# A change to a kernel

A Trainium2 kernel in raw Bass. Each change is traced through the code before it is run; then its result is given, and at the end why.

## The inputs

From the reference program:

~~~python
D_MODEL = 1024
BATCH = 1
SEQ = 512
DEPTH = 2
DEC_BATCH = 8
DEC_SEQ = 4
PAST_LEN = 256
PAGE_SIZE = 128
N_AB = (DEPTH + 1) // 2
N_C = DEPTH // 2
D_A = D_MODEL // 2
H_B = 8
HEAD_DIM = (D_MODEL // 2) // H_B
D_B = H_B * HEAD_DIM
CONV_WIDTH = 31
D_IN_AB = 2 * D_A + 3 * D_B + H_B
D_MIX_AB = D_A + D_B
D_C = D_MODEL
H_C = 8
C_HD = D_C // H_C
CHUNK = 128
Q_BLOCK = 128
D_FF = 4 * D_MODEL
POOL_NUM = 5
POOL_DEN = 4
FORGET_BIAS_MEAN = 3.0
RMS_EPS = 1e-6
LN_EPS = 1e-5
ATTN_SCALE = HEAD_DIM ** -0.5
kernel_name = 'hybrid_conformer_fox_chunkmlp_step'
~~~

The reference program's inputs, by name, type and shape:

~~~text
x_prompt: float32 [1, 512, 1024]
x_sample: float32 [8, 4, 1024]
cache_k: float32 [1, 20, 128, 8, 64]
cache_v: float32 [1, 20, 128, 8, 64]
cache_logf: float32 [1, 20, 128, 8]
state_conv: float32 [1, 8, 30, 512]
page_table: int32 [8, 2]
norm_mix_g: float32 [2, 1024]
norm_ffn_g: float32 [2, 1024]
w_in_ab: float32 [1, 1024, 2568]
b_forget: float32 [1, 8]
q_norm_g: float32 [1, 64]
k_norm_g: float32 [1, 64]
conv_w: float32 [1, 31, 512]
conv_b: float32 [1, 512]
conv_ln_g: float32 [1, 512]
conv_ln_b: float32 [1, 512]
w_out_ab: float32 [1, 1024, 1024]
w_in_c: float32 [1, 1024, 2048]
sgu_ln_g: float32 [1, 1024]
sgu_ln_b: float32 [1, 1024]
w_spatial: float32 [1, 8, 128, 128]
b_spatial: float32 [1, 8, 128]
w_out_c: float32 [1, 1024, 1024]
w_ff_up: float32 [2, 1024, 4096]
w_ff_down: float32 [2, 4096, 1024]
~~~

## The kernel

This version passes the check below. Parts that the changes do not touch are left out, as marked.

~~~python
from contextlib import ExitStack
import concourse.bass as bass
from concourse import mybir
F32 = mybir.dt.float32
F32R = mybir.dt.float32r
BF16 = mybir.dt.bfloat16
I32 = mybir.dt.int32
# ... lines 8 to 14 stand in the diff
RMS_EPS = 1e-6
LN_EPS = 1e-5
INPUTS = ["x_prompt", "x_sample", "cache_k", "cache_v", "cache_logf", "state_conv", "page_table",
# ... lines 18 to 20 left out
def output_shapes(a):
    batch, seq, d = a["x_prompt"]
    nb, nq, _ = a["x_sample"]
    nab, _, _, heads, hd = a["cache_k"]
# ... lines 25 to 35 left out
        self.engine, self.sem, self.count = engine, sem, 0
# ... lines 37 to 40 left out
def build(nc, i, o):
    D = i["x_prompt"].shape[2]
    S = i["x_prompt"].shape[1]
    NB, NQ, _ = i["x_sample"].shape
    H, HD = i["cache_k"].shape[3:]
    PAGE = i["cache_k"].shape[2]
    PAGES = i["page_table"].shape[1]
    TAPS = i["conv_w"].shape[1]
    HIST = TAPS - 1
    DA = i["conv_w"].shape[2]
    FF = i["w_ff_up"].shape[2]
    NS = NB * NQ
    T = NS + S
    HALF = T // 2
    KT = D // P
    CT = DA // P
    QT = S // P
    TT = QT + 1
    CHUNKS = FF // D
    PAIRS = H // 2
    HQ = H * NQ
    NEWC = PAGES * PAGE
    KS = NEWC + NS
    assert (D, S, NS, H, HD, PAGE, PAGES) == (1024, 512, 32, 8, 64, 128, 2) and HQ == 32
    def tok(t):
        return (0, NS) if t == 0 else (NS + P * (t - 1), NS + P * t)
# ... lines 67 to 71 left out
    with ExitStack() as ctx:
        def sem(name):
            return ctx.enter_context(nc.semaphore(name))
        where = [nc.sbuf_base + (-nc.sbuf_base) % 64]
        def at(name, shape, dt, offset):
            return nc.alloc_sbuf_tensor_at(name, shape, dt, offset=offset)
# ... lines 78 to 82 left out
        def sb(name, shape, dt):
            n = 2 if dt == BF16 else 4
            for s in shape[1:]:
                n *= s
            return at(name, shape, dt, room(n))
        TB = T * 4
        xT = sb("xT", [P, KT, T], F32)
# ... lines 90 to 93 left out
        r_all = sb("r_all", [P, T], F32)
        zone_sq = room(3 * TB)
        zone_t = room(4 * TB)
        ident = sb("ident", [P, P], F32)
        tri = sb("tri", [P, P], F32)
        ones = sb("ones", [P, P], F32)
# ... lines 100 to 114 stand in the diff
        glu_new = sb("glu_new", [P, CT, NS], F32)
        zone_e = where[0]
        A_hi, A_lo = at("A_hi", [P, KT, T], F32R, reg1), at("A_lo", [P, KT, T], F32R, reg1 + KT * TB)
# ... lines 118 to 122 left out
        st_nat = at("st_nat", [P, 2, DA], F32, reg2 + TT * D * 4)
        rows = at("rows", [60, P], F32, reg2 + TT * D * 4 + 2 * DA * 4)
        cw_nat = at("cw_nat", [TAPS, DA], F32, reg2 + TT * D * 4 + 2 * DA * 4 + 512)
# ... lines 126 to 129 left out
        ssq = at("ssq", [P, T], F32, zone_sq)
        sq = at("sq", [P, 2, T], F32, zone_sq + TB)
# ... lines 132 to 139 left out
        zone_kT = where[0]
        kT = sb("kT", [P, H, T], F32)
        v_nat = sb("v_nat", [P, TT, H * HD], F32)
# ... lines 143 to 146 left out
        nat_buf = sb("nat_buf", [P, 3, 4, HD + 2], F32)
        zone_pt = where[0]
        lf_pg = at("lf_pg", [P, PAGES, NB, H], F32, spare)
# ... lines 150 to 155 stand in the diff
        self_q = at("self_q", [H * NB, 2, P], F32, reg1 + 5760)
        assert 6784 <= CT * TB
        kc_T = [at(f"kc_T{s}", [P, PAIRS, NEWC], F32, zone_glu + 4096 * s) for s in range(2)]
        v_pg = [at(f"v_pg{b}", [P, PAGES, H * HD], F32, (zone_kT if b < 4 else reg2) + (b % 4) * 2 * TB)
# ... lines 160 to 165 stand in the diff
        pt_sb = at("pt_sb", [1, NB * PAGES], I32, zone_pt + 8192 - 64 - 1536)
        assert zone_pt + 6656 <= nc.sbuf_usable_end
# ... lines 168 to 179 left out
        V_MIX, V_FFN, V_CB, V_CG, V_CL, V_SG, V_SB = [0, 8], [16, 24], 32, 36, 40, 44, 52
        ps = ctx.enter_context(nc.psum_tensor("ps", [P, 8, 512], F32))
        def result(s):
            return ps[:, 2 * s:2 * s + 2, 0:HALF]
        def glu_window(c):
            rows_ = glu_s[:, c, :, :]
            return bass.AP(rows_.tensor, rows_.offset, [list(rows_.ap[0]), [HIST + NQ, NB], [1, NQ], [1, TAPS]])
        def two(ap):
            return ap.rearrange("p (s c) -> p s c", s=2)
        raw_in = [sem(f"raw_in{s}") for s in range(2)]
        hi_done, lo_done, tile_done, evac_done = sem("hi_done"), sem("lo_done"), sem("tile_done"), sem("evac_done")
# ... lines 191 to 194 left out
        xh_done, xl_done, sq_done, ssq_done = sem("xh_done"), sem("xl_done"), sem("sq_done"), sem("ssq_done")
        stat_done, sqrt_done, r_done = sem("stat_done"), sem("sqrt_done"), sem("r_done")
        ah_done, al_done, cyh_done = sem("ah_done"), sem("al_done"), sem("cyh_done")
        consts, vec_in, vec_T, vec_ok = sem("consts"), sem("vec_in"), sem("vec_T"), sem("vec_ok")
        st_in, st_T, bc_in, wfg_in, wfg_ok = sem("st_in"), sem("st_T"), sem("bc_in"), sem("wfg_in"), sem("wfg_ok")
        x_in = [sem(f"x_in{g}") for g in range(4)]
        xc_done, prod_done, psum_red, bd_zero, prep_done, silu_done = (sem("xc_done"), sem("prod_done"), sem("psum_red"),
# ... lines 202 to 208 stand in the diff
        s_done, max_done, exp_done, p_ready, pT_done, pT_evac = (sem("s_done"), sem("max_done"), sem("exp_done"),
                                                                sem("p_ready"), sem("pT_done"), sem("pT_evac"))
        pv_done, mh_done, ml_done = sem("pv_done"), sem("mh_done"), sem("ml_done")
        pt_in, lf_in = sem("pt_in"), sem("lf_in")
        kpg_in = [sem(f"kpg_in{s}") for s in range(2)]
        vpg_in = [sem(f"vpg_in{b}") for b in range(NB)]
        kcT_done, kcT_evac, sc_done = sem("kcT_done"), sem("kcT_evac"), sem("sc_done")
# ... lines 216 to 221 stand in the diff
                                                    sem("w4_ok"), sem("bs_in"))
        g_done, vn_T, vn_ok, mix_done, mix_ok = sem("g_done"), sem("vn_T"), sem("vn_ok"), sem("mix_done"), sem("mix_ok")
# ... lines 224 to 228 left out
        w_in = i["w_in_ab"][0].rearrange("(k p) n -> p k n", p=P)
# ... lines 230 to 234 left out
        def _(sp):
            def load(b, even, lo, hi):
                if not (isinstance(b, int) and b < 2):
                    sp.wait_ge(lo_done, 2 * b - 2)
                for dst, src in (lo, hi):
                    sp.dma_start(w_raw[:, even, dst[0]:dst[1], dst[2]:dst[3]], src).then_inc(raw_in[even], 16)
            def by_rows(w, c0):
                return [((4 * s, 4 * s + 4, 0, 256), w[:, 4 * s:4 * s + 4, c0:c0 + 256]) for s in range(2)]
            for g in range(4):
                c0, c1 = 256 * g, 256 * g + 256
# ... lines 245 to 252 stand in the diff
            n_pool = i["cache_k"].shape[1]
            page = [sp.value_load(pt_sb[0:1, s:s + 1], min_val=0, max_val=n_pool - 1) for s in range(NB * PAGES)]
            lf_rows = i["cache_logf"][0].rearrange("n k h -> (n k) h")
            sp.wait_ge(st_T, 1)
            for b in range(NB):
                for g in range(PAGES):
                    sp.dma_start(lf_pg[:, g, b, :],
                                 lf_rows[bass.ds(page[PAGES * b + g] * PAGE, PAGE), :]).then_inc(lf_in, 16)
# ... lines 261 to 266 left out
            def gather(cache, slot, b, arrived):
                src = cache[0].rearrange("n k h d -> (n k) (h d)")
                for g in range(PAGES):
                    sp.dma_start(slot[:, g, :], src[bass.ds(page[PAGES * b + g] * PAGE, PAGE), :]).then_inc(arrived, 16)
# ... lines 271 to 309 left out
            for g, (c0, c1) in enumerate(((0, 512), (512, 768), (768, 1024))):
                sp.wait_ge(y_ok, c1 // P)
                sp.dma_start(o["y_prompt"][0].rearrange("(t p) d -> p t d", p=P)[:, :, c0:c1],
                             y_nat[:, 1:TT, c0:c1]).then_inc(stored, 16)
                sp.dma_start(o["y_sample"].rearrange("b q d -> (b q) d")[:, c0:c1],
                             y_nat[0:NS, 0, c0:c1]).then_inc(stored, 16)
            sp.wait_ge(stored, 6 * 16)
        @block.gpsimd
        def _(pool):
# ... lines 319 to 323 left out
            link = Chain(pool, pool_seq)
            def mask(ap, pattern, op, base, mult, fill):
                link(pool.affine_select(out=ap, in_=ap, compare_op=op, fill=fill, base=base,
                                        pattern=pattern, channel_multiplier=mult))
            link(pool.memset(ident[:, :], 0.0))
            mask(ident[:, :], [[-1, P]], ALU.not_equal, 0, 1, 1.0)
# ... lines 330 to 336 stand in the diff
            link(pool.memset(ident_b[:, :], 0.0))
            mask(ident_b[:, :], [[-1, P]], ALU.not_equal, 0, 1, 1.0)
            link(pool.memset(mask_b[:, :], 0.0))
            mask(mask_b[:, :], [[-1, P]], ALU.is_ge, 0, 1, NEG)
            link(pool.memset(maskT_b[:, :, :], 0.0))
            for g in range(2):
                m4 = maskT_b[:, g, :].rearrange("p (b h q) -> p b h q", b=4, h=H)
                mask(m4, [[-NQ, 4], [0, H], [0, NQ]], ALU.is_ge, -4 * NQ * g, 1, NEG)
                mask(m4, [[NQ, 4], [0, H], [1, NQ]], ALU.is_ge, 4 * NQ * g, -1, NEG)
            link(pool.memset(sel[:, :, :], 0.0))
# ... lines 347 to 352 stand in the diff
                for k in range(1, KT):
                    pool.wait_ge(sq_done, done + k + 1)
                    if k > 1:
# ... lines 356 to 365 stand in the diff
            link(pool.affine_select(out=lf_exp[:, :, :], in_=logf[0:NS, 0:1, :].broadcast_to([NS, NB, H]),
                                    compare_op=ALU.is_ge, fill=0.0, base=0, pattern=[[-NQ, NB], [0, H]],
                                    channel_multiplier=1))
            pool.affine_select(out=lf_exp[:, :, :], in_=lf_exp[:, :, :], compare_op=ALU.is_ge, fill=0.0,
                               base=NQ - 1, pattern=[[NQ, NB], [0, H]], channel_multiplier=-1).then_inc(lfe_ok, 1)
            for c in range(CT):
# ... lines 372 to 376 left out
                pool.tensor_tensor(prod[c % 2][:, :, :, :], window, taps, ALU.mult).then_inc(prod_done, 1)
            pool.wait_ge(glu_nat_ok, 2)
            for b in range(NB):
                pool.dma_start(o["conv_sample"][0, b, HIST - NQ:, :],
                               glu_nat[NQ * b:NQ * b + NQ, 0, :]).then_inc(glu_stored, 16)
            pool.dma_start(o["conv_prompt"][0, 0], glu_nat[0:HIST, 1, :]).then_inc(glu_stored, 16)
# ... lines 383 to 421 left out
        def _(pe):
            def tile(j, n, hi, lo, first_waits=None, k0=0, kn=KT):
                pe.wait_ge(lo_done, n + 1)
                pe.wait_ge(evac_done, ordinal(n) - 2)
                s = j % 2
                for k in range(KT):
                    if first_waits is not None:
                        first_waits(k)
                    for wt, mv, at_ in ((w_hi, hi, 0), (w_lo, hi, 1), (w_hi, lo, 2)):
                        for half in range(2):
                            mm = pe.matmul(ps[:, 2 * s + half, 0:HALF], wt[:, j % 4, k, :],
                                           mv[:, k, half * HALF:(half + 1) * HALF],
                                           start=(k == 0 and at_ == 0), stop=(k == KT - 1 and at_ == 2))
                mm.then_inc(tile_done, 1)
            def statistics(index):
                pe.wait_ge(ssq_done, (index + 1) * (KT - 1))
                for half in range(2):
# ... lines 439 to 451 stand in the diff
                    pe.wait_ge(xc_done, k - 1)
                for t in range(TT):
                    n, (c0, c1) = (NS if t == 0 else P), tok(t)
                    bank, off = (0, c0) if t < 3 else (1, c0 - tok(3)[0])
                    mm = pe.transpose(ps[:, 2 * (k % 2) + bank, off:off + n], x_nat[0:n, t, P * k:P * k + P],
                                      ident[0:n, 0:n])
                mm.then_inc(tile_done, 1)
            pe.wait_ge(st_in, 32)
            for g in range(2):
                for c in range(CT):
                    mm = pe.transpose(ps[:, 6 + g, 120 * c:120 * c + 4 * HIST], st_nat[0:4 * HIST, g, P * c:P * c + P],
                                      ident[0:4 * HIST, 0:4 * HIST])
# ... lines 464 to 478 stand in the diff
            for j in range(8):
                tile(j, N_GLU + j, A_hi, A_lo, xg_ready(0) if j == 0 else None)
                if j == 0:
                    pe.wait_ge(vec_ok, 4)
# ... lines 483 to 492 stand in the diff
                        for t in range(s + 1, QT):
                            mm = pe.matmul(ps[:, 5, H * t:H * t + H], ones[:, :], logf[:, H * (s + 1):H * (s + 2)],
                                           start=False, stop=(s == t - 1), skip_group_check=True)
                    mm.then_inc(fc_done, 1)
            def forget_sums():
                pe.wait_ge(lf_in, NB * PAGES * 16)
# ... lines 499 to 508 left out
                pe.matmul(f[:, NEWC:KS], lf1, ones[:, 0:NS], start=False, stop=True,
                          skip_group_check=True).then_inc(fs_done, 1)
            def turn_heads(m):
# ... lines 512 to 516 left out
                for h in range(4):
                    mm = pe.transpose(ps[0:HD + 2, 4 + m % 2, P * h:P * h + n], nat_buf[0:n, m % 3, h, :],
# ... lines 519 to 619 left out
            def sample_scores(b):
                g, b4 = b // 4, b % 4
                out = ps[:, g, :]
                if b4 == 0:
# ... lines 624 to 629 left out
                    for c0, c1 in ((0, 128), (128, 256), (256, KS)):
                        pe.matmul(out[:, c0:c1], self_q[:, g, :], ones_row[:, 0:c1 - c0], start=False, stop=False,
                                  skip_group_check=True)
                    pe.matmul(out[:, NEWC:KS], maskT_b[:, g, :], ident_b[0:NS, 0:NS], start=False, stop=False,
                              skip_group_check=True)
# ... lines 635 to 638 left out
                for p2 in range(PAIRS):
                    mm = pe.matmul(out[HQ * b4:HQ * b4 + HQ, 0:NEWC], q_bd[:, p2, b, :], kc_T[b % 2][:, p2, :],
                                   start=False, stop=(p2 == PAIRS - 1), skip_group_check=True)
                mm.then_inc(sc_done, 1)
            def turn_sample(g):
# ... lines 644 to 649 left out
                pe.transpose(out[0:NS, 2 * P:3 * P], prob_s[:, g, NEWC:KS], ident[:, :]).then_inc(spT_done, 1)
            def sample_new_values(g):
# ... lines 652 to 671 stand in the diff
                    turn_pages(b + 1)
                sample_scores(b)
# ... lines 674 to 676 left out
            for b in range(4):
                sample_values(b)
            turn_sample(1)
# ... lines 680 to 690 stand in the diff
            def turn_y(k):
                pe.wait_ge(evac_done, ordinal(N_END - 8 + k))
# ... lines 693 to 698 left out
                pe.transpose(ps[0:NS, 6 + k % 2, 0:P], xT[:, k, 0:NS], ident[:, :]).then_inc(yT_done, 1)
# ... lines 700 to 773 left out
        def _(act):
            link = Chain(act, act_seq)
            def split_hi(j, n, wait=None):
                b = j // 2
                act.wait_ge(raw_in[b % 2], 32 * (n // 4 + 1) if isinstance(n, int) else wait)
                act.activation(w_hi[:, j % 4], w_raw[:, b % 2, :, P * (j % 2):P * (j % 2) + P], ACT.Copy)\
                   .then_inc(hi_done, 1)
            def x_hi(k, gain, hi):
                act.activation(hi[:, k, :], xT[:, k, :], ACT.Copy, scale=vec[:, gain + k:gain + k + 1]).then_inc(xh_done, 1)
            def x_square(k, index):
                if k >= 3:
                    act.wait_ge(ssq_done, index * (KT - 1) + k - 2)
                dst = ssq[:, :] if k == 0 else sq[:, k % 2, :]
                act.activation(dst, xT[:, k, :], ACT.Square).then_inc(sq_done, 1)
# ... lines 788 to 796 left out
            for r0, src in ((V_MIX[0], i["norm_mix_g"].rearrange("l (k p) -> (l k) p", p=P)),
                            (V_FFN[0], i["norm_ffn_g"].rearrange("l (k p) -> (l k) p", p=P)),
                            (V_CB, col(i["conv_b"][0])), (V_CG, col(i["conv_ln_g"][0])),
                            (V_CL, col(i["conv_ln_b"][0])), (V_SG, col(i["sgu_ln_g"][0])),
# ... lines 801 to 813 stand in the diff
                act.activation(xT[:, k, c3:T], ps[:, 2 * (k % 2) + 1, 0:T - c3], ACT.Copy).then_inc(xc_done, 1)
                act.wait_ge(evac_done, k + 1)
# ... lines 816 to 829 stand in the diff
                act.wait_ge(evac_done, ordinal(n))
                if j % 2 == 1:
                    if j >= 3:
                        act.wait_ge(glu_done, j // 2)
                    act.activation(a_f[:, 0, :], t_f[:, 1, :], ACT.Sigmoid).then_inc(sig_done, 1)
# ... lines 835 to 843 stand in the diff
                act.wait_ge(nat_done, m + 1)
                src = ps[0:n, m % 4, 0:256]
                if blk < 4:
                    if m >= 2:
                        act.wait_ge(nat_ready, m - 1)
                    act.activation(nat_sq[0:n, m % 2, :], src, ACT.Square, scale=r_nat[0:n, t:t + 1]).then_inc(nat_sq_done, 1)
                    act.activation(nat_raw[0:n, m % 2, :], src, ACT.Copy, scale=r_nat[0:n, t:t + 1]).then_inc(nat_evac, 1)
                else:
                    act.activation(v_nat[0:n, t, 256 * (blk - 4):256 * (blk - 3)], src, ACT.Copy,
                                   scale=r_nat[0:n, t:t + 1]).then_inc(nat_evac, 1)
            def nat_root(m):
                n = NS if m % TT == 0 else P
                act.wait_ge(nat_rs, m + 1)
                act.activation(n_small[0:n, 2 + m % 2, :], n_small[0:n, m % 2, :], ACT.Sqrt, bias=eps[0:n, 0:1],
                               scale=1.0 / HD).then_inc(nat_sqrt, 1)
# ... lines 859 to 944 left out
            def sample_copy(g):
                act.wait_ge(spT_done, g + 1)
                act.activation(p_sT[:, g, 0:2, :], ps[:, 2, 0:2 * P].rearrange("p (a c) -> p a c", a=2), ACT.Copy)
                act.activation(p_sT[0:NS, g, 2, :], ps[0:NS, 2, 2 * P:3 * P], ACT.Copy).then_inc(spT_evac, 1)
            act.wait_ge(conv_done, CT * TAPS)
            act.wait_ge(glu_nT, 2)
            for b in range(NB):
                page_copy(b, 0)
                page_copy(b, 1)
                if b < CT:
                    act.wait_ge(cy_done, b + 1)
                    act.activation(c_f[:, b, :], c_f[:, b, :], ACT.Silu, bias=vec[:, V_CL + b:V_CL + b + 1],
                                   scale=vec[:, V_CG + b:V_CG + b + 1]).then_inc(silu_done, 1)
# ... lines 958 to 964 left out
            for c in range(CT):
# ... lines 966 to 978 stand in the diff
                round_x(j, V_FFN[0], 1, B_hi)
                split_hi(j, n + 4)
            def ffn_chunk(layer, c, last, after_first=None):
                n0, base = N_FF[layer] + 16 * c, FFA[layer] + 8 * c
                for j in range(16):
# ... lines 984 to 986 left out
                    act.wait_ge(evac_done, ordinal(n))
                    if j < 8:
# ... lines 989 to 991 left out
                        act.activation(A_hi[:, j, :], t_f[:, j % 2, :], ACT.Square).then_inc(ah_done, 1)
# ... lines 993 to 1059 left out
        def _(dve):
            link = Chain(dve, dve_seq)
            def evacuate_to(dst, s, r=True):
                return dve.tensor_tensor(two(dst), result(s), two(r_all[:, :]), ALU.mult)
            def split_lo(j, n):
                dve.wait_ge(hi_done, n + 1)
                dve.tensor_tensor(w_lo[:, j % 4, :, :], w_raw[:, (j // 2) % 2, :, P * (j % 2):P * (j % 2) + P],
                                  w_hi[:, j % 4, :, :].bitcast(F32), ALU.subtract).then_inc(lo_done, 1)
            def rest_x(k, gain, index, hi, lo):
                dve.wait_ge(xh_done, KT * index + k + 1)
                dve.scalar_tensor_tensor(out=lo[:, k, :], in0=xT[:, k, :], scalar=vec[:, gain + k:gain + k + 1],
                                         in1=hi[:, k, :].bitcast(F32), op0=ALU.mult, op1=ALU.subtract)\
                   .then_inc(xl_done, 1)
# ... lines 1073 to 1096 stand in the diff
            for g in range(2):
                for c in range(CT):
                    cp = dve.tensor_copy(glu_s[:, c, 4 * g:4 * g + 4, 0:HIST],
# ... lines 1100 to 1121 stand in the diff
                        dve.wait_ge(conv_done, u - 1)
                        dve.scalar_tensor_tensor(out=c_f[:, c, NS:T], in0=glu_p[:, c, tap:tap + S],
                                                 scalar=conv_wT[:, c, tap:tap + 1], in1=c_f[:, c, NS:T],
                                                 op0=ALU.mult, op1=ALU.add).then_inc(conv_done, 1)
# ... lines 1126 to 1133 left out
            for j in range(8):
# ... lines 1135 to 1140 left out
                evacuate_to(t_f[:, j % 2, :], j % 2).then_inc(evac_done, 1)
                split_lo(j + 3, n + 3)
                if j == 1:
# ... lines 1144 to 1149 stand in the diff
                    dve.tensor_tensor(glu_p[:, c, HIST:HIST + S], t_f[:, 0, NS:T], a_f[:, 0, NS:T], ALU.mult)
                    dve.tensor_tensor(glu_s[:, c, :, HIST:HIST + NQ],
                                      t_f[:, 0, 0:NS].rearrange("p (b q) -> p b q", b=NB),
                                      a_f[:, 0, 0:NS].rearrange("p (b q) -> p b q", b=NB), ALU.mult)
# ... lines 1154 to 1160 stand in the diff
                    dve.tensor_scalar(f_aug[:, 1, H:TT * H, 1], ps[:, 5, 0:QT * H], -1.0, None, ALU.mult)\
                       .then_inc(fc_ok, 1)
            def sums(m):
                n = NS if m % TT == 0 else P
                dve.wait_ge(nat_sq_done, m + 1)
                dve.tensor_reduce(n_small[0:n, m % 2, :], nat_sq[0:n, m % 2, :].rearrange("p (h d) -> p h d", h=4),
                                  AX_X, ALU.add).then_inc(nat_rs, 1)
# ... lines 1168 to 1231 left out
            for s in range(H * QT):
# ... lines 1233 to 1246 left out
                if s > LN_VAR + 3 and s - LN_VAR - 4 < CT:
                    c = s - LN_VAR - 4
                    dve.tensor_tensor(c_f[:, c, :], c_f[:, c, :], r_all[:, :], ALU.mult).then_inc(cy_done, 1)
            assert next_step[0] >= CT * TAPS
            share(H * QT - 1)
            for c in range(H * QT - LN_VAR - 4, CT):
                dve.tensor_tensor(c_f[:, c, :], c_f[:, c, :], r_all[:, :], ALU.mult).then_inc(cy_done, 1)
            pair_lo(PAIRS - 1)
            def sample_max(g):
                dve.wait_ge(sc_done, 4 * (g + 1))
                dve.tensor_reduce(mx[:, g:g + 1], ps[:, g, 0:KS], AX_X, ALU.max, negate=True).then_inc(smax_done, 1)
            def sample_share(g):
                dve.wait_ge(sexp_done, g + 1)
                link(dve.reciprocal(ri[:, g:g + 1], rs[:, g:g + 1]))
                dve.tensor_scalar(prob_s[:, g, :], prob_s[:, g, :], ri[:, g:g + 1], None, ALU.mult).then_inc(sp_ready, 1)
            for g in range(2):
                sample_max(g)
                sample_share(g)
# ... lines 1265 to 1273 stand in the diff
            for j in range(8):
                n = N_OUT + j
# ... lines 1276 to 1371 left out
~~~

## The check

Each version is built for the chip and then run in the instruction-level simulator with its race detector on. The run must end, and the outputs must be finite and agree with the reference within bounds. A version can fail by a data race, a semaphore race, a deadlock, NaN or inf, wrong values, a read of memory that it has not written, or a refusal by the build. The simulator fills memory that was never written with NaN and refuses most reads of bytes that still belong to an earlier tile. The race detector takes semaphore waits and drains, with what follows from them, as order. Queue order serves between TensorE's matmuls and transposes, except in the row-tile case below; on another engine it does not order a compute instruction's write after an earlier compute instruction's read, whatever the distance. It also counts as data races, when nothing orders them, two engines on one PSUM bank and 32-partition quadrant, reads included; two matmuls from different row tiles of one tiling mode into one bank and quadrant; and two Pool instructions in which different Q7 cores both read or both write the same 16 partitions, the cores being counted from each operand's start partition. A wait on an engine's compute instruction covers its earlier compute instructions. Most reads of SBUF or PSUM bytes last written under another tensor's name are refused, padding included.

## Change 1, to the kernel above

~~~diff
--- before.py
+++ after.py
@@ -8,7 +8,7 @@
 ACT = mybir.ActivationFunctionType
 ALU = mybir.AluOpType
 AX_X = mybir.AxisListType.X
-CONV_GLU, CONV_QK, CONV_V, CONV_ATT = 4, 2, 4, 2
+CONV_GLU, CONV_QK, CONV_V, CONV_ATT = 4, 2, 3, 3
 LN_MEAN, LN_VAR = 18, 23
 P = 128
 NEG = -1.0e30
@@ -100,15 +100,16 @@
         ident_b = sb("ident_b", [P, P], BF16)
         mask_b = sb("mask_b", [P, P], BF16)
         maskT_b = sb("maskT_b", [NS, 2, P], BF16)
+        head_is = sb("head_is", [P, H], F32)
+        heads = sb("heads", [P, 4, H], F32)
         sel = sb("sel", [H * NB, 2, P], F32)
         vec = sb("vec", [P, 60], F32)
         conv_wT = sb("conv_wT", [P, CT, 32], F32)
         qk_gain = sb("qk_gain", [P, 2, HD], F32)
-        bf_b = sb("bf_b", [P, H], F32)
+        bf_c = sb("bf_c", [H, 1], F32)
         eps = sb("eps", [P, 2], F32)
         r_nat = sb("r_nat", [P, TT], F32)
-        wfg = sb("wfg", [P, KT, H], F32)
-        f_small = sb("f_small", [P, 4, TT * H], F32)
+        f_small = sb("f_small", [P, TT * H], F32)
         f_aug = sb("f_aug", [P, 2, TT * H, 2], F32)
         n_small = sb("n_small", [P, 6, 4], F32)
         soft = sb("soft", [P, 4, 4], F32)
@@ -150,6 +151,10 @@
         lf_exp = at("lf_exp", [NS, NB, H], F32, spare + 512)
         spare += 768
         pT = [sb("pT0", [P, 1664], F32), at("pT1", [P, 1664], F32, spare)]
+        wf_raw = at("wf_raw", [P, KT, P], F32, zone_kT)
+        wf_hi = at("wf_hi", [P, KT, P], F32R, zone_kT + 4096)
+        wf_lo = at("wf_lo", [P, KT, P], F32R, zone_kT + 8192)
+        gate = at("gate", [H, 4, T], F32, zone_kT + 12288)
         q_bd = at("q_bd", [P, PAIRS, NB, HQ], F32, reg1)
         kn_T = at("kn_T", [P, PAIRS, NS], F32, reg1 + 4096)
         nf_T = at("nf_T", [H * NB, KS], F32, reg1 + 4608)
@@ -160,6 +165,7 @@
                 for b in range(NB)]
         prod = [at(f"prod{s}", [P, NB, NQ, TAPS], F32, spare + 4 * NS * TAPS * s) for s in range(2)]
         at_s = at("at_s", [P, PAIRS, NS], F32, zone_sq + 8 * KS)
+        own = at("own", [P, 2, H * HD], F32, zone_t)
         assert 768 + 8 * NS * TAPS <= CT * TB and 8 * KS + 512 <= 3 * TB
         p_sT = at("p_sT", [P, 2, 3, P], F32, zone_nb)
         glu_nat = at("glu_nat", [NS, 2, DA], F32, zone_pt)
@@ -202,7 +208,7 @@
                                                                    sem("bd_zero"), sem("prep_done"), sem("silu_done"))
         act_seq, dve_seq, pool_seq = sem("act_seq"), sem("dve_seq"), sem("pool_seq")
         natsq, rn_ms, rn_sqrt, rn_ok = sem("natsq"), sem("rn_ms"), sem("rn_sqrt"), sem("rn_ok")
-        fg_done, z_ok, ln_ok, logf_ok = sem("fg_done"), sem("z_ok"), sem("ln_ok"), sem("logf_ok")
+        logT_ok, log_T, fg_done, z_ok, ln_ok, logf_ok = sem("logT_ok"), sem("log_T"), sem("fg_done"), sem("z_ok"), sem("ln_ok"), sem("logf_ok")
         fc_done, fc_ok = sem("fc_done"), sem("fc_ok")
         sig_done, glu_done, conv_done = sem("sig_done"), sem("glu_done"), sem("conv_done")
         glu_nT, glu_nat_ok = sem("glu_nT"), sem("glu_nat_ok")
@@ -216,6 +222,7 @@
         fs_done, smp_ok, ss_done, smax_done, sexp_done, sp_ready = (sem("fs_done"), sem("smp_ok"), sem("ss_done"),
                                                                   sem("smax_done"), sem("sexp_done"), sem("sp_ready"))
         spT_done, spT_evac, spv_done = sem("spT_done"), sem("spT_evac"), sem("spv_done")
+        own_done, own_T, ats_ok = sem("own_done"), sem("own_T"), sem("ats_ok")
         cm_done, cx_done, cs_done, cv_done, cr_done, cy_done, cyo_done = (sem("cm_done"), sem("cx_done"), sem("cs_done"),
                                                                        sem("cv_done"), sem("cr_done"), sem("cy_done"), sem("cyo_done"))
         ws_in, ws_Tps, ws_ok, w4_ps, w4_ok, bs_in = (sem("ws_in"), sem("ws_Tps"), sem("ws_ok"), sem("w4_ps"),
@@ -245,8 +252,8 @@
                 sp.dma_start(x_nat[0:NS, 0, c0:c1], i["x_sample"].rearrange("b q d -> (b q) d")[:, c0:c1]).then_inc(x_in[g], 16)
                 sp.dma_start(x_nat[:, 1:TT, c0:c1],
                              i["x_prompt"][0].rearrange("(t p) d -> p t d", p=P)[:, :, c0:c1]).then_inc(x_in[g], 16)
-                if g < 2:
-                    load(g, g, *[((0, KT, P * s, P * s + P), w_in[:, :, DA * s + P * g:DA * s + P * g + P])
+                if g % 2 == 1:
+                    load(g // 2, g // 2, *[((0, KT, P * s, P * s + P), w_in[:, :, DA * s + P * (g // 2):DA * s + P * (g // 2) + P])
                                  for s in range(2)])
             sp.dma_start(pt_sb[:, :], i["page_table"].rearrange("(a b) g -> a (b g)", a=1)).then_inc(pt_in, 16)
             sp.wait_ge(pt_in, 16)
@@ -330,7 +337,15 @@
             link(pool.memset(ones[:, :], 1.0))
             link(pool.memset(eps[:, 0:1], RMS_EPS))
             link(pool.memset(eps[:, 1:2], LN_EPS))
+            link(pool.memset(wf_raw[:, :, :], 0.0))
             pool.memset(r_nat[:, :], 1.0).then_inc(consts, 1)
+            for g in range(2):
+                pool.dma_start(st_nat[0:4 * HIST, g, :],
+                               i["state_conv"][0, 4 * g:4 * g + 4].rearrange("b w c -> (b w) c")).then_inc(st_in, 16)
+            pool.dma_start(wf_raw[:, :, 0:H], w_in[:, :, 2 * DA + 3 * H * HD:]).then_inc(wfg_in, 16)
+            pool.dma_start(qk_gain[:, 0, :], i["q_norm_g"][0:1, :].broadcast_to([P, HD])).then_inc(bc_in, 16)
+            pool.dma_start(qk_gain[:, 1, :], i["k_norm_g"][0:1, :].broadcast_to([P, HD])).then_inc(bc_in, 16)
+            pool.dma_start(bf_c[:, :], i["b_forget"].rearrange("a h -> h a")).then_inc(bc_in, 16)
             link(pool.memset(tri[:, :], 1.0))
             mask(tri[:, :], [[1, P]], ALU.is_ge, 0, -1, 0.0)
             link(pool.memset(glu_p[:, :, 0:HIST], 0.0))
@@ -347,6 +362,11 @@
             for g in range(2):
                 mask(sel[:, g, :].rearrange("p (b h q) -> p b h q", b=4, h=H), [[-H, 4], [-1, H], [0, NQ]],
                      ALU.not_equal, -4 * H * g, 1, 1.0)
+            link(pool.memset(heads[:, :, :], 1.0))
+            mask(heads[:, :, :], [[-HQ, 4], [-NQ, H]], ALU.is_ge, 0, 1, 0.0)
+            mask(heads[:, :, :], [[HQ, 4], [NQ, H]], ALU.is_ge, NQ - 1, -1, 0.0)
+            link(pool.tensor_tensor(heads[:, 0:2, :], heads[:, 0:2, :], heads[:, 2:4, :], ALU.add))
+            link(pool.tensor_tensor(head_is[:, :], heads[:, 0, :], heads[:, 1, :], ALU.add))
             pool.memset(f_aug[:, :, :, :], 1.0).then_inc(consts, 1)
             def square_sums():
                 done = norm[0] * KT
@@ -356,10 +376,9 @@
                         pool.wait_ge(ssq_done, norm[0] * (KT - 1) + k - 1)
                     pool.tensor_tensor(ssq[:, :], ssq[:, :], sq[:, k % 2, :], ALU.add).then_inc(ssq_done, 1)
                 norm[0] += 1
-            norm = [0]
-            square_sums()
+            norm = [1]
             pool.wait_ge(logf_ok, 1)
-            logf = f_small[:, 3, :].rearrange("p (t h) -> p t h", h=H)
+            logf = f_small[:, :].rearrange("p (t h) -> p t h", h=H)
             store(o["logf_prompt"][0, 0].rearrange("(t p) h -> p t h", p=P), logf[:, 1:TT, :])
             store(o["logf_sample"][0].rearrange("b q h -> (b q) h"), logf[0:NS, 0, :])
             store(o["conv_sample"][0][:, 0:HIST - NQ, :], i["state_conv"][0][:, NQ:, :])
@@ -439,13 +458,16 @@
                     mm = pe.matmul(ps[:, 6 + half, 0:HALF], ones[:, :], ssq[:, half * HALF:(half + 1) * HALF],
                                    start=True, stop=True)
                 mm.then_inc(stat_done, 1)
+            def turn_vectors():
+                pe.wait_ge(vec_in, 8 * 16)
+                pe.transpose(ps[:, 4, 0:60], rows[:, :], ident[0:60, 0:60])
+                for c in range(CT):
+                    mm = pe.transpose(ps[:, 5, 32 * c:32 * c + TAPS], cw_nat[:, P * c:P * c + P], ident[0:TAPS, 0:TAPS])
+                mm.then_inc(vec_T, 1)
             pe.wait_ge(consts, 1)
-            pe.wait_ge(vec_in, 8 * 16)
-            pe.transpose(ps[:, 4, 0:60], rows[:, :], ident[0:60, 0:60])
-            for c in range(CT):
-                mm = pe.transpose(ps[:, 5, 32 * c:32 * c + TAPS], cw_nat[:, P * c:P * c + P], ident[0:TAPS, 0:TAPS])
-            mm.then_inc(vec_T, 1)
             for k in range(KT):
+                if k == 2:
+                    turn_vectors()
                 pe.wait_ge(x_in[k // 2], 32)
                 if k >= 2:
                     pe.wait_ge(evac_done, k - 1)
@@ -464,15 +486,19 @@
             mm.then_inc(st_T, 1)
             def forget_gates():
                 pe.wait_ge(vec_ok, 2)
-                pe.wait_ge(xc_done, KT)
-                pe.wait_ge(wfg_ok, 1)
-                pe.wait_ge(evac_done, KT)
+                pe.wait_ge(wfg_ok, 2)
+                for k in range(KT):
+                    for wt, mv, at_ in ((wf_hi, A_hi, 0), (wf_lo, A_hi, 1), (wf_hi, A_lo, 2)):
+                        for half in range(2):
+                            mm = pe.matmul(ps[:, 4 + half, 0:HALF], wt[:, k, :], mv[:, k, half * HALF:(half + 1) * HALF],
+                                           start=(k == 0 and at_ == 0), stop=(k == KT - 1 and at_ == 2))
+                mm.then_inc(fg_done, 1)
+            def turn_gates():
+                pe.wait_ge(logT_ok, 1)
                 for t in range(TT):
-                    c0 = 0 if t == 0 else tok(t)[0]
-                    for k in range(KT):
-                        mm = pe.matmul(ps[:, 4, H * t:H * t + H], xT[:, k, c0:c0 + P], wfg[:, k, :],
-                                       start=(k == 0), stop=(k == KT - 1))
-                mm.then_inc(fg_done, 1)
+                    c0, c1 = tok(t)
+                    mm = pe.transpose(ps[0:c1 - c0, 4, H * t:H * t + H], gate[:, 3, c0:c1], ident[0:H, 0:H])
+                mm.then_inc(log_T, 1)
             def xg_ready(index):
                 return lambda k: pe.wait_ge(xl_done, KT * index + k + 1)
             pe.wait_ge(xc_done, KT)
@@ -483,10 +509,12 @@
                     statistics(0)
                 if j == 1:
                     forget_gates()
-                if j == 4:
+                if j == 3:
+                    turn_gates()
+                if j == 5:
                     pe.wait_ge(logf_ok, 1)
                     pe.wait_ge(consts, 2)
-                    logf = f_small[:, 3, :]
+                    logf = f_small[:, :]
                     pe.matmul(ps[:, 5, 0:QT * H], tri[:, :], logf[:, H:TT * H], start=True, stop=False,
                               skip_group_check=True)
                     for s in range(QT - 1):
@@ -652,20 +680,22 @@
                 pe.wait_ge(spT_evac, g + 1)
                 if g == 0:
                     pe.wait_ge(ml_done, PAIRS)
-                out = ps[:, 5, 0:NB * HQ].rearrange("p (b a c) -> p b a c", b=NB, a=PAIRS)
+                else:
+                    pe.wait_ge(cr_done, 1)
+                pe.matmul(ps[:, 5 + g, :], p_sT[0:NS, g, 2, :], v_nat[0:NS, 0, :], start=True, stop=False,
+                          skip_group_check=True)
+            def sample_values(b):
+                g, c = b // 4, HQ * (b % 4)
+                pe.wait_ge(vpg_in[b], 32)
+                for u in range(PAGES):
+                    mm = pe.matmul(ps[c:c + HQ, 5 + g, :], p_sT[:, g, u, c:c + HQ], v_pg[b][:, u, :], start=False,
+                                   stop=(u == PAGES - 1), skip_group_check=True)
+                mm.then_inc(spv_done, 1)
+            def turn_values(g):
+                pe.wait_ge(own_done, g + 1)
                 for p2 in range(PAIRS):
-                    weight = p_sT[0:NS, g, 2, :].rearrange("p (b c) -> p b c", b=4)[:, :, 8 * p2:8 * p2 + 8]
-                    pe.matmul(out[:, 4 * g:4 * g + 4, p2, :], v_nat[0:NS, 0, P * p2:P * p2 + P], weight,
-                              start=(g == 0 and p2 == 0), stop=False, skip_group_check=True)
-            def sample_values(b):
-                g, b4 = b // 4, b % 4
-                pe.wait_ge(vpg_in[b], 32)
-                for p2 in range(PAIRS):
-                    c = HQ * b4 + 8 * p2
-                    for u in range(PAGES):
-                        mm = pe.matmul(ps[:, 5, 32 * b + 8 * p2:32 * b + 8 * p2 + 8], v_pg[b][:, u, P * p2:P * p2 + P],
-                                       p_sT[:, g, u, c:c + 8], start=False, stop=(u == PAGES - 1), skip_group_check=True)
-                mm.then_inc(spv_done, 1)
+                    mm = pe.transpose(ps[:, 3 + g, P * p2:P * p2 + P], own[:, g, P * p2:P * p2 + P], ident[:, :])
+                mm.then_inc(own_T, 1)
             turn_pages(0)
             for b in range(NB):
                 if b + 1 < NB:
@@ -680,11 +710,14 @@
             sample_new_values(1)
             for b in range(4, NB):
                 sample_values(b)
+                if b == 4:
+                    turn_values(0)
+            turn_values(1)
             def merged_ready(k):
                 if k < CT:
                     pe.wait_ge(cyo_done, k + 1)
                 else:
-                    pe.wait_ge(ml_done, PAIRS + 1)
+                    pe.wait_ge(ml_done, PAIRS + 2)
             pe.wait_ge(spT_evac, 2)
             for j in range(8):
                 tile(j, N_OUT + j, A_hi, A_lo, merged_ready if j == 0 else None)
@@ -801,13 +834,6 @@
                             (V_SB, col(i["sgu_ln_b"][0]))):
                 act.dma_start(rows[r0:r0 + src.shape[0], :], src).then_inc(vec_in, 16)
             act.dma_start(cw_nat[:, :], i["conv_w"][0]).then_inc(vec_in, 16)
-            for g in range(2):
-                act.dma_start(st_nat[0:4 * HIST, g, :],
-                              i["state_conv"][0, 4 * g:4 * g + 4].rearrange("b w c -> (b w) c")).then_inc(st_in, 16)
-            act.dma_start(wfg[:, :, :], w_in[:, :, 2 * DA + 3 * H * HD:]).then_inc(wfg_in, 16)
-            act.dma_start(qk_gain[:, 0, :], i["q_norm_g"][0:1, :].broadcast_to([P, HD])).then_inc(bc_in, 16)
-            act.dma_start(qk_gain[:, 1, :], i["k_norm_g"][0:1, :].broadcast_to([P, HD])).then_inc(bc_in, 16)
-            act.dma_start(bf_b[:, :], i["b_forget"][0:1, :].broadcast_to([P, H])).then_inc(bc_in, 16)
             c3 = tok(3)[0]
             for k in range(KT):
                 act.wait_ge(tile_done, k + 1)
@@ -816,14 +842,20 @@
                 act.wait_ge(xc_done, k + 1)
                 act.wait_ge(vec_ok, 1)
                 x_hi(k, V_MIX[0], A_hi)
+                if k == 4:
+                    split_hi(0, 0)
+            split_hi(1, 1)
+            for k in range(KT):
                 x_square(k, 0)
-                if k % 2 == 1:
-                    split_hi(k // 2, k // 2)
+            act.wait_ge(wfg_in, 16)
+            act.activation(wf_hi[:, :, :], wf_raw[:, :, :], ACT.Copy).then_inc(wfg_ok, 1)
+            split_hi(2, 2)
             act.wait_ge(consts, 1)
             for t in range(TT):
                 n = NS if t == 0 else P
                 link(act.activation(x_nat[0:n, t, :], x_nat[0:n, t, :], ACT.Square, accum_out=r_nat[0:n, t:t + 1]))
             root(0)
+            split_hi(3, 3)
             act.activation(r_nat[:, :], r_nat[:, :], ACT.Sqrt, bias=eps[:, 0:1], scale=1.0 / D).then_inc(rn_sqrt, 1)
             for j in range(8):
                 n = N_GLU + j
@@ -835,9 +867,9 @@
                 split_hi(j, n + 4)
                 if j == 1:
                     act.wait_ge(z_ok, 1)
-                    link(act.activation(f_small[:, 1, :], f_small[:, 0, :], ACT.Abs))
-                    link(act.activation(f_small[:, 1, :], f_small[:, 1, :], ACT.Exp, scale=-1.0))
-                    act.activation(f_small[:, 2, :], f_small[:, 1, :], ACT.Ln, bias=1.0).then_inc(ln_ok, 1)
+                    link(act.activation(gate[:, 1, :], gate[:, 0, :], ACT.Abs, bias=bf_c[:, :]))
+                    link(act.activation(gate[:, 1, :], gate[:, 1, :], ACT.Exp, scale=-1.0))
+                    act.activation(gate[:, 2, :], gate[:, 1, :], ACT.Ln, bias=1.0).then_inc(ln_ok, 1)
             def nat_step(m):
                 blk, t = m // TT, m % TT
                 n = NS if t == 0 else P
@@ -966,13 +998,9 @@
                 act.wait_ge(silu_done, c + 1)
                 act.activation(A_hi[:, c, :], c_f[:, c, :], ACT.Copy).then_inc(cyh_done, 1)
             sample_copy(1)
-            act.wait_ge(spv_done, NB)
-            att = ps[:, 5, 0:NB * HQ].rearrange("p (b a h q) -> p a h b q", b=NB, a=PAIRS, h=2)
-            for half in range(2):
-                rows_ = slice(HD * half, HD * half + HD)
-                a_ = act.activation(at_s[rows_, :, :].rearrange("p a (b q) -> p a b q", b=NB), att[rows_, :, half], ACT.Copy)
-            link(a_)
-            act.activation(A_hi[:, CT:KT, 0:NS], at_s[:, :, :], ACT.Copy).then_inc(mh_done, 1)
+            for g in range(2):
+                act.wait_ge(ats_ok, g + 1)
+                act.activation(A_hi[:, CT:KT, 16 * g:16 * g + 16], at_s[:, :, 16 * g:16 * g + 16], ACT.Copy).then_inc(mh_done, 1)
             for j in range(8):
                 n = N_OUT + j
                 act.wait_ge(evac_done, ordinal(n))
@@ -1073,24 +1101,32 @@
             def invert_r(index):
                 dve.wait_ge(sqrt_done, index + 1)
                 link(dve.reciprocal(r_all[:, :], r_all[:, :]))
-            dve.wait_ge(vec_T, 1)
-            dve.tensor_copy(vec[:, :], ps[:, 4, 0:60]).then_inc(vec_ok, 1)
-            dve.tensor_copy(conv_wT[:, :, 0:TAPS], ps[:, 5, 0:32 * CT].rearrange("p (c w) -> p c w", w=32)[:, :, 0:TAPS])\
-               .then_inc(vec_ok, 1)
-            dve.wait_ge(vec_ok, 1)
+            def columns():
+                dve.wait_ge(vec_T, 1)
+                dve.tensor_copy(vec[:, :], ps[:, 4, 0:60]).then_inc(vec_ok, 1)
+                dve.tensor_copy(conv_wT[:, :, 0:TAPS],
+                                ps[:, 5, 0:32 * CT].rearrange("p (c w) -> p c w", w=32)[:, :, 0:TAPS]).then_inc(vec_ok, 1)
+                dve.wait_ge(vec_ok, 1)
             c3 = tok(3)[0]
             for k in range(KT):
                 dve.wait_ge(tile_done, k + 1)
                 dve.tensor_copy(xT[:, k, 0:c3], ps[:, 2 * (k % 2), 0:c3]).then_inc(evac_done, 1)
+                if k == 1:
+                    columns()
                 if k >= 1:
                     rest_x(k - 1, V_MIX[0], 0, A_hi, A_lo)
-                if k >= 2 and k % 2 == 0:
-                    split_lo(k // 2 - 1, k // 2 - 1)
+                if k == 6:
+                    split_lo(0, 0)
             rest_x(KT - 1, V_MIX[0], 0, A_hi, A_lo)
-            dve.wait_ge(wfg_in, 16)
-            dve.tensor_tensor(wfg[:, :, :], wfg[:, :, :],
-                              vec[:, V_MIX[0]:V_MIX[0] + KT].rearrange("p (k a) -> p k a", a=1).broadcast_to([P, KT, H]),
-                              ALU.mult).then_inc(wfg_ok, 1)
+            split_lo(1, 1)
+            for k in range(1, KT):
+                dve.wait_ge(sq_done, k + 1)
+                if k > 1:
+                    dve.wait_ge(ssq_done, k - 1)
+                dve.tensor_tensor(ssq[:, :], ssq[:, :], sq[:, k % 2, :], ALU.add).then_inc(ssq_done, 1)
+            dve.wait_ge(wfg_ok, 1)
+            dve.tensor_tensor(wf_lo[:, :, :], wf_raw[:, :, :], wf_hi[:, :, :].bitcast(F32), ALU.subtract).then_inc(wfg_ok, 1)
+            split_lo(2, 2)
             dve.wait_ge(bc_in, 48)
             link(dve.tensor_scalar(qk_gain[:, 0, :], qk_gain[:, 0, :], float(HD) ** -0.5, None, ALU.mult))
             dve.wait_ge(st_T, 1)
@@ -1100,22 +1136,19 @@
                                          ps[:, 6 + g, 120 * c:120 * c + 4 * HIST].rearrange("p (b w) -> p b w", b=4))
                 cp.then_inc(vec_ok, 1)
             def gates():
-                dve.wait_ge(rn_sqrt, 1)
-                link(dve.reciprocal(r_nat[:, :], r_nat[:, :]))
                 dve.wait_ge(fg_done, 1)
-                for t in range(TT):
-                    z = dve.scalar_tensor_tensor(out=f_small[:, 0, H * t:H * t + H], in0=ps[:, 4, H * t:H * t + H],
-                                                 scalar=r_nat[:, t:t + 1], in1=bf_b[:, :], op0=ALU.mult, op1=ALU.add)
-                z.then_inc(z_ok, 1)
+                dve.tensor_tensor(two(gate[:, 0, :]), ps[0:H, 4:6, 0:HALF], two(r_all[0:H, :]), ALU.mult).then_inc(z_ok, 1)
             def log_forget():
+                dve.wait_ge(z_ok, 1)
+                link(dve.tensor_scalar(gate[:, 3, :], gate[:, 0, :], bf_c[:, :], 0.0, ALU.add, ALU.min))
                 dve.wait_ge(ln_ok, 1)
-                dve.scalar_tensor_tensor(out=f_small[:, 3, :], in0=f_small[:, 0, :], scalar=0.0, in1=f_small[:, 2, :],
-                                         op0=ALU.min, op1=ALU.subtract).then_inc(logf_ok, 1)
+                dve.tensor_tensor(gate[:, 3, :], gate[:, 3, :], gate[:, 2, :], ALU.subtract).then_inc(logT_ok, 1)
             def conv(steps):
                 for u in range(next_step[0], min(next_step[0] + steps, CT * TAPS)):
                     pair, tap, c = u // (2 * TAPS), u % (2 * TAPS) // 2, 2 * (u // (2 * TAPS)) + u % 2
                     if tap == 0:
                         dve.wait_ge(glu_done, c + 1)
+                        dve.wait_ge(consts, 2)
                         dve.tensor_scalar(c_f[:, c, NS:T], glu_p[:, c, 0:S], conv_wT[:, c, 0:1],
                                           vec[:, V_CB + c:V_CB + c + 1], ALU.mult, ALU.add).then_inc(conv_done, 1)
                     else:
@@ -1144,6 +1177,12 @@
                     gates()
                 if j == 2:
                     log_forget()
+                if j == 3:
+                    dve.wait_ge(rn_sqrt, 1)
+                    link(dve.reciprocal(r_nat[:, :], r_nat[:, :]))
+                if j == 4:
+                    dve.wait_ge(log_T, 1)
+                    dve.tensor_copy(f_small[:, :], ps[:, 4, 0:TT * H]).then_inc(logf_ok, 1)
                 if j % 2 == 1:
                     c = j // 2
                     dve.wait_ge(sig_done, c + 1)
@@ -1154,7 +1193,7 @@
                     dve.tensor_tensor(glu_new[:, c, :], t_f[:, 0, 0:NS], a_f[:, 0, 0:NS], ALU.mult).then_inc(glu_done, 1)
                 if 4 <= j:
                     conv(CONV_GLU)
-                if j == 5:
+                if j == 6:
                     dve.wait_ge(fc_done, 1)
                     dve.wait_ge(consts, 2)
                     dve.tensor_copy(f_aug[:, 0, H:TT * H, 0], ps[:, 5, 0:QT * H])
@@ -1265,9 +1304,29 @@
             for c in range(CT):
                 dve.wait_ge(cyh_done, c + 1)
                 dve.tensor_tensor(A_lo[:, c, :], c_f[:, c, :], A_hi[:, c, :].bitcast(F32), ALU.subtract).then_inc(cyo_done, 1)
-            dve.wait_ge(mh_done, PAIRS + 1)
-            dve.tensor_tensor(A_lo[:, CT:KT, 0:NS], at_s[:, :, :], A_hi[:, CT:KT, 0:NS].bitcast(F32), ALU.subtract)\
-               .then_inc(ml_done, 1)
+            def own_heads(g):
+                dve.wait_ge(spv_done, 4 * (g + 1))
+                dve.tensor_tensor(own[:, g, :].rearrange("p (h d) -> p h d", h=H),
+                                  ps[:, 5 + g, :].rearrange("p (h d) -> p h d", h=H),
+                                  head_is[:, :].rearrange("p (h a) -> p h a", a=1).broadcast_to([P, H, HD]),
+                                  ALU.mult).then_inc(own_done, 1)
+            def gather_heads(g):
+                dve.wait_ge(own_T, g + 1)
+                for p2 in range(PAIRS):
+                    a_ = dve.tensor_reduce(at_s[:, p2, 16 * g:16 * g + 16].rearrange("p (b q) -> p b q", b=4),
+                                           ps[:, 3 + g, P * p2:P * p2 + P].rearrange("p (b h q) -> p b q h", b=4, h=H),
+                                           AX_X, ALU.add)
+                a_.then_inc(ats_ok, 1)
+            def sampled_lo(g):
+                dve.wait_ge(mh_done, PAIRS + 1 + g)
+                dve.tensor_tensor(A_lo[:, CT:KT, 16 * g:16 * g + 16], at_s[:, :, 16 * g:16 * g + 16],
+                                  A_hi[:, CT:KT, 16 * g:16 * g + 16].bitcast(F32), ALU.subtract).then_inc(ml_done, 1)
+            own_heads(0)
+            gather_heads(0)
+            sampled_lo(0)
+            own_heads(1)
+            gather_heads(1)
+            sampled_lo(1)
             def add_to_x(k, n, s):
                 dve.wait_ge(tile_done, ordinal(n))
                 dve.tensor_tensor(two(xT[:, k, :]), result(s), two(xT[:, k, :]), ALU.add).then_inc(evac_done, 1)
~~~

### Trace

1. Hunks, in order.
- `CONV_V, CONV_ATT` go from 4, 2 to 3, 3: pacing of `conv`.
- SBUF: `head_is`, `heads`, `bf_c` [8,1] added; `wfg`, `bf_b` dropped; `f_small` becomes [P,40].
- `wf_raw`, `wf_hi`, `wf_lo`, `gate` at `zone_kT` + 0, 4096, 8192, 12288; `own` at `zone_t`.
- New semaphores `logT_ok`, `log_T`, `own_done`, `own_T`, `ats_ok`.
- SP: weight loads move to g = 1, 3.
- Pool: memset of `wf_raw`; the `st_in`, `wfg_in`, `bc_in` DMAs move here; head masks; the first `square_sums` leaves.
- PE: `turn_vectors` at k = 2; `forget_gates` into banks 4, 5; `turn_gates` into bank 4 at j = 3; cumulative sum at j = 5; sample values into banks 5+g; `turn_values` into banks 3+g; `ml_done` wait becomes `PAIRS + 2`.
- ACT: DMAs removed; squares and splits reordered; `wf_hi`; gate chain on `gate`; `ats_ok` copies.
- DVE: `columns`, `ssq` sums, `wf_lo`, `gates`, `log_forget`, the `f_small` copy at j = 4, `f_aug` at j = 6, `own_heads`, `gather_heads`, `sampled_lo`.

2. `wf_raw`. Does the Pool DMA into columns 0:8 race the memset? The memset goes through `link`, which the Pool code uses between dependent instructions; the body of `Chain` is left out. Taken as increment plus wait, it orders the DMA. ACT waits `wfg_in` 16, DVE waits `wfg_ok` 1, PE waits `wfg_ok` 2, and value 2 needs both increments in that order. Each `wf_` tensor is 8·128·4 = 4096 bytes; `gate` is 4·544·4 = 8704 and ends at 20992, past `kT` (17408) into `v_nat` (10240 more). The later writers of `kT` and `v_nat` follow PE work that comes after j = 5. No fault.

3. Opening loop. PE at k = 2 waits `vec_in` 128, increments `vec_T`, then waits `evac_done` 1 and `xc_done` 1. ACT at k = 0 increments `xc_done` before `act.wait_ge(vec_ok, 1)`. DVE evacuates k = 0 and k = 1 (tiles issued before `turn_vectors`), then `columns` raises `vec_ok` to 2. PE k = 3 needs `xc_done` 2, which ACT gives once `vec_ok` is 1. No cycle. SP still issues `load(0,0)` and `load(1,1)`, and `split_hi(0,0)` and `split_hi(1,1)` both wait `raw_in[0]` 32.

4. First sums of squares. ACT writes `ssq` at k = 0, `sq[:,1]` at k = 1, `sq[:,0]` at k = 2; k = 3 waits `ssq_done` 1, k = 7 waits 5. DVE at k waits `sq_done` k+1 and `ssq_done` k−1. DVE yields 7 increments, which `statistics(0)` needs, and Pool starts at `norm = [1]`. ACT's squares of `x_nat` overwrite it in place, after `xc_done` 8 has covered PE's transposes. Closed.

5. Gates in banks 4, 5. `vec_ok` 2 covers DVE's reads of both banks by `columns`. `A_lo` is covered by `xg_ready(0)` in tile 0. `gates` waits `fg_done`; ACT waits `z_ok`; `log_forget` waits `z_ok` and `ln_ok`. With z = g + `bf_c`, the result is min(z,0) − ln(1+exp(−|z|)), as before, and the norm gain is already in `A_hi`. ACT's read of `bf_c` follows `z_ok`, which follows DVE's `bc_in` 48 wait. `turn_gates` waits `logT_ok`, which covers DVE's earlier read of banks 4:6. The j = 5 matmul into bank 5 waits `logf_ok`. These orders hold.

6. What `turn_gates` writes. The line is `pe.transpose(ps[0:c1 - c0, 4, H * t:H * t + H], gate[:, 3, c0:c1], ident[0:H, 0:H])`.
- t = 0: `tok(0)` = (0, 32), so partitions 0:32, columns 0:8.
- t = 1..4: 128 partitions, columns 8:40.
DVE then copies `ps[:, 4, 0:TT * H]`, all 128 partitions. Were partitions 32:128, columns 0:8 ever written? `forget_gates` wrote `ps[:, 4 + half, 0:HALF]` with a 128-column stationary `wf_hi[:, k, :]`, so all 128 partitions and columns 0:272 of bank 4 hold values. Rows 8 and up come from the zeroed columns of `wf_raw`, so they are 0. The Trainium skill, PSUM — Partial Sum Buffer, says a first matmul clears bits and leaves data, so those zeros stay readable. The name is still `ps`. The readers take `logf[0:NS, 0, ...]` or columns from 8 on. Finite and unused.

7. Head masks. With p = 32b + 4h + q: the first mask keeps p − 32b' − 4h' ≥ 0, the second keeps 3 − p + 32b' + 4h' ≥ 0. So `heads[p, b', h']` is 1 only for b' = b, h' = h. Summing over b' gives `head_is[p, h']` = 1 at h' = h. Both adds stay on the same partitions, and `consts` 2 comes after them.

8. Sample values. The opening matmul has K = 32, M = 128, N = 512, `start=True`, and fills bank 5+g. The page matmuls have K = 128, M = 32, with output partitions c:c+32 for c = 0, 32, 64, 96, the form `sample_scores` uses. They add where the opening matmul set the bits. All start at row 0, so no second row tile is involved. Is bank 6 free for g = 1? `statistics` and the state transposes use it; the change waits `cr_done` 1, and the lines that read bank 6 last and increment `cr_done` are left out. For bank 5 the `ml_done` wait is unchanged.

9. `own`, banks 3 and 4. `own_heads(0)` waits `spv_done` 4 and reads bank 5 while PE writes bank 6: different banks. `own` is 4096 bytes inside the 8704 of `zone_t`. The declarations of `t_f` and `a_f` are left out. DVE's first evacuation of the output tiles comes after `sampled_lo(1)`, and `own_T` 2 has covered PE's reads by then. `turn_values(0)` writes bank 3 after `own_done` 1, while `sample_copy(1)` reads bank 2. `turn_values(1)` writes bank 4 while `gather_heads(0)` may read bank 3. Earlier readers of banks 3 and 4 (`page_copy`, prompt attention) are left out. Tile 0 waits `ml_done` 6 at k = 4; tile 1 writes banks 2, 3 after that, and `ml_done` 6 follows both gathers.

10. Values. After the transpose, partition = (h' mod 2)·64 + d for pair p2, and column = 32b + 4h + q. Summing over h keeps only h = h'. The destination column 16g + 4b + q is the token index. One PSUM input per DVE instruction, fp32.

11. Cycle check at the end. ACT runs `sample_copy(1)` before waiting `ats_ok` 1. DVE reaches `own_heads(0)` after `sample_share(1)` and the `cyh_done` waits, none of which need `turn_values`. `mh_done` reaches 5, 6 and `ml_done` 5, 6 in sequence, since each `ats_ok` comes before its copy. No cycle.

12. Convolution pacing. `assert next_step[0] >= CT * TAPS` needs 124 steps. GLU gives 4·4 = 16; the other call counts and the layer-norm start at `LN_MEAN` = 18 are left out. 32 attention steps at 3 more than offset one step fewer per V call. The new `consts` 2 wait covers the `glu_p` memset.

13. Weighing. No printed line shows a certain fault. Possible faults lie in unseen lines: reuse of banks 3, 4, 6 and `zone_t`. The riskiest new access in view is the 128-partition copy of bank 4 into `f_small`; the full-width `forget_gates` matmul and `dve.wait_ge(log_T, 1)` close it. The forecast is a pass, with a data race the likeliest alternative.

Verdict before the run: it passes the check (chance of passing: 57 in 100).

### Result

The version passed the check.

## Why change 1 passed

A near version failed with a data race:

~~~text
RaceCondition: Single-core race (core 0)
READ(glu_p_100) without proper synchronization with prior op WRITE(glu_p_100) which is Pool instruction #21, but this READ is only synchronized with Pool instructions through #12.
Prior Instruction I-933 :  PL Memset wait:S[pool_seq]>=8 out=[dt.float32@glu_p_100_set:[[2168, 128], [542, 4], [1, 30]]] mode=Const constant=0  update:S[pool_seq]++1
[cut]
~~~

From that version to this one:

~~~diff
--- before.py
+++ after.py
@@ -1149,4 +1149,5 @@
                     if tap == 0:
                         dve.wait_ge(glu_done, c + 1)
+                        dve.wait_ge(consts, 2)
                         dve.tensor_scalar(c_f[:, c, NS:T], glu_p[:, c, 0:S], conv_wT[:, c, 0:1],
                                           vec[:, V_CB + c:V_CB + c + 1], ALU.mult, ALU.add).then_inc(conv_done, 1)
~~~

The weakest place was DVE's read of the convolution history, `glu_p[:, c, 0:S]` at tap 0. Pool zeroes its first 30 columns with `link(pool.memset(glu_p[:, :, 0:HIST], 0.0))`. The message names that write: its pattern `[542, 4], [1, 30]` is 4 rows of 30 + 512, and `pool_seq>=8` matches the eight printed linked instructions before it. The reader is not named; it is likely the tap 0 `tensor_scalar` at j = 4.

In the earlier kernel Pool ran the first `square_sums()` after that memset. Its `ssq_done` increments led through `statistics(0)`, and likely `root(0)` and `invert_r`, to DVE. The change moves those sums to DVE, so that chain is gone. `glu_done` comes from DVE itself, and DVE's other `consts` 2 wait stands at j = 6, after `conv` starts at j = 4. The near version's read was therefore ordered only through Pool #12, while the write is #21.

`dve.wait_ge(consts, 2)` closes this: the second increment sits on the `f_aug` memset, later on Pool. The rule comes from the check: a wait on an engine's compute instruction covers its earlier compute instructions. The Trainium skill, Trainium Architecture — The Big Picture, says engines synchronize only through semaphores. Behaviour on a chip was not run.

The trace in hindsight. Step 9 is partly false, without harm to its verdict. It has `turn_values(1)` write bank 4 while `gather_heads(0)` may read bank 3, and `turn_values(0)` write bank 3 while `sample_copy(1)` reads bank 2. PE first waits `own_done` 2, which DVE raises after `gather_heads(0)`, and `spT_evac` 2, which ends `sample_copy(1)`, so neither pair can overlap. Step 12 held the deciding fact, "The new `consts` 2 wait covers the `glu_p` memset", but in one line and without the reason it had become necessary. Step 4 checked the moved sums without listing the Pool-to-DVE order that left with them, and step 13 ranked the bank 4 copy as the riskiest access instead.

Step 2 (`Chain`, later writers of `kT` and `v_nat`), step 8 (`cr_done`, bank 6), step 9 (`zone_t`, earlier readers of banks 3 and 4) and step 12 (the 124-step count) rested on left-out lines or a guess. The pass settles these for the simulator only.

To carry over. When a block with semaphore increments moves off an engine, list that engine's earlier writes (here a Pool memset) whose readers were ordered only through those increments. Then find, for each one, a wait that stands before the first read.
